# A change to a kernel

A Trainium2 kernel in raw Bass. Each change is traced through the code before it is run; then its result is given, and at the end why.

## The inputs

From the reference program:

~~~python
D_MODEL = 1024
BATCH = 1
SEQ = 1024
DEPTH = 1
DEC_BATCH = 8
DEC_SEQ = 8
PAST_LEN = 8192
PAGE_SIZE = 128
EPS = 1e-6
CONV_W = 4
LRU_WIDTH = D_MODEL
LRU_BLOCKS = 16
LRU_BLOCK = LRU_WIDTH // LRU_BLOCKS
LRU_C = 8.0
GLA_HEADS = 4
GLA_DK = D_MODEL // (2 * GLA_HEADS)
GLA_DV = D_MODEL // GLA_HEADS
GLA_RANK = 16
GLA_TAU = 16.0
GLA_CHUNK = 64
SSD_HEADS = 16
SSD_HEADDIM = D_MODEL // SSD_HEADS
SSD_WIDTH = SSD_HEADS * SSD_HEADDIM
SSD_GROUPS = 2
SSD_STATE = 64
SSD_CHUNK = 64
SSD_CONV_CH = SSD_WIDTH + 2 * SSD_GROUPS * SSD_STATE
MEM_TOKENS = 256
XA_HEADS = 4
XA_HD = D_MODEL // XA_HEADS
D_FF = 256 * (-(-(8 * D_MODEL) // (3 * 256)))
N_BRANCH = 3
IN_SIZES = (LRU_WIDTH, LRU_WIDTH,
            GLA_HEADS * GLA_DK, GLA_HEADS * GLA_DK, GLA_HEADS * GLA_DV, GLA_HEADS * GLA_DV, GLA_RANK,
            SSD_WIDTH, SSD_CONV_CH, SSD_HEADS,
            N_BRANCH * D_MODEL)
N_IN = sum(IN_SIZES)
kernel_name = 'hybrid_lru_gla_ssd_decoder_step'
~~~

The reference program's inputs, by name, type and shape:

~~~text
x_prompt: float32 [1, 1024, 1024]
x_sample: float32 [8, 8, 1024]
mem_prompt: float32 [1, 256, 1024]
state_lru_h: float32 [1, 8, 1024]
state_lru_conv: float32 [1, 8, 3, 1024]
state_gla_S: float32 [1, 8, 4, 128, 256]
state_ssd_h: float32 [1, 8, 16, 64, 64]
state_ssd_conv: float32 [1, 8, 3, 1280]
cache_mem_k: float32 [1, 8, 256, 4, 256]
cache_mem_v: float32 [1, 8, 256, 4, 256]
norm_mix: float32 [1, 1024]
w_in: float32 [1, 1024, 10528]
lru_conv_w: float32 [1, 4, 1024]
lru_conv_b: float32 [1, 1024]
lru_wa: float32 [1, 16, 64, 64]
lru_ba: float32 [1, 1024]
lru_wx: float32 [1, 16, 64, 64]
lru_bx: float32 [1, 1024]
lru_lambda: float32 [1, 1024]
w_lru_out: float32 [1, 1024, 1024]
gla_w_alpha: float32 [1, 16, 512]
gla_b_alpha: float32 [1, 512]
gla_norm: float32 [1, 256]
w_gla_out: float32 [1, 1024, 1024]
ssd_conv_w: float32 [1, 4, 1280]
ssd_conv_b: float32 [1, 1280]
ssd_dt_bias: float32 [1, 16]
ssd_a_log: float32 [1, 16]
ssd_d: float32 [1, 16]
ssd_norm: float32 [1, 1024]
w_ssd_out: float32 [1, 1024, 1024]
w_mix_out: float32 [1, 1024, 1024]
norm_xattn: float32 [1, 1024]
norm_mem: float32 [1, 1024]
w_xq: float32 [1, 1024, 1024]
w_xk: float32 [1, 1024, 1024]
w_xv: float32 [1, 1024, 1024]
w_xo: float32 [1, 1024, 1024]
norm_ffn: float32 [1, 1024]
w_ffn_gate: float32 [1, 1024, 2816]
w_ffn_up: float32 [1, 1024, 2816]
w_ffn_down: float32 [1, 2816, 1024]
norm_final: float32 [1024]
~~~

## The kernel

This version passes the check below. Parts that the changes do not touch are left out, as marked.

~~~python
from contextlib import ExitStack
import concourse.bass as bass
from concourse import mybir
F32 = mybir.dt.float32
F32R = mybir.dt.float32r
ALU = mybir.AluOpType
ACT = mybir.ActivationFunctionType
AX_X = mybir.AxisListType.X
P = 128
D = 1024
DT = D // P
LP = 1024
NB = 8
LS = 8
TS = NB * LS
T = LP + TS
TT = LP // P
# ... lines 18 to 26 left out
XH, XD = 4, 256
# ... lines 28 to 36 left out
R_NMIX, R_NX, R_NFFN, R_NFIN, R_NMEM, R_NSSD, R_GLA, NROW = 40, 41, 42, 43, 44, 45, 46, 47
Q_CONV, Q_CW, Q_CB, QROW = 0, 24, 28, 29
def plan():
    w, jobs = [], ["pk0", "pk1"] + [f"xt{c}" for c in range(TT + 1)]
    def use(tiles, *names):
        jobs.extend(names)
        if len(tiles) == 2 and len(w) % SLOTS == SLOTS - 1:
            tiles = tiles[::-1]
        w.extend((*tile, names[-1]) for tile in tiles)
# ... lines 46 to 49 left out
    for t in range(DT):
        use([("in", C_LX + t * P)], f"lx{t}")
        use([("in", C_LG + t * P)], f"lg{t}")
        jobs.extend([f"lr{t}", f"li{t}"])
    jobs.append("lt")
# ... lines 55 to 57 left out
    for h in range(GH):
        jobs.append(f"ga{h}")
# ... lines 60 to 62 left out
        jobs.append(f"gt{h}")
        for v in range(2):
            use([("in", C_R + h * DV + v * P)], f"gr{h}_{v}")
        jobs.extend(f"go{h}_{c}" for c in range(TT + 1))
    out_jobs(1, "gla_out")
    jobs.append("dtt")
    for t in range(CT):
        use([("in", C_XBC + t * P)], f"sx{t}")
        if t:
            jobs.append(f"st{t - 1}")
    for t in range(DT):
# ... lines 74 to 87 stand in the diff
        if t in (4, 5):
            jobs.append(f"mt{t - 4}")
    for t in range(DT):
        use([("xk", t * P)], f"mk{t}")
        if t == 1:
            jobs.append("xn")
        if t == 6:
            jobs.append("kt0")
    for t in range(DT):
        use([("xv", t * P)], f"mv{t}")
        if t == 1:
            jobs.append("kt1")
        if t == 3:
            jobs.append("vt0")
    jobs.append("vt1")
    for t in range(DT):
        use([("xq", t * P)], f"xq{t}")
    jobs.append("xs0")
    for c in range(TT + 1):
        if c + 1 < TT:
            jobs.append(f"xs{c + 1}")
        if c == TT:
            jobs.append(f"xs{c}")
        jobs.extend([f"xp{c}", f"xv{c}"])
    for t in range(DT):
        use([("xo", t * P)], f"xo{t}")
    jobs.append("fn")
# ... lines 115 to 120 left out
    jobs.extend(f"yt{c}" for c in range(TT + 1))
    return w, jobs
# ... lines 123 to 128 left out
def build(nc, ins, outs, stop=99):
    I, O = ins, outs
    ctx = ExitStack()
    with ctx:
        def sb(name, shape, dt=F32):
            return ctx.enter_context(nc.sbuf_tensor(name, shape, dt))
        def sem(name):
            return ctx.enter_context(nc.semaphore(name))
# ... lines 137 to 140 left out
        HALF = 4 * DT * T
        Hh = at("Hh", [P, DT, T], F32R, 0)
        Hl = at("Hl", [P, DT, T], F32R, HALF)
        Yh = at("Yh", [P, DT, T], F32R, 2 * HALF)
        Yl = at("Yl", [P, DT, T], F32R, 3 * HALF)
# ... lines 146 to 159 left out
        ones = sb("ones", [P, P])
# ... lines 161 to 167 left out
        YT = sb("YT", [P, T // 2])
        rmask = YT[:].bitcast(mybir.dt.bfloat16)
        PV = sb("PV", [P, DT, NROW])
# ... lines 171 to 174 left out
        NSC = sb("NSC", [P, DT])
        LAM = sb("LAM", [P, 4, DT])
        EPSC = sb("EPSC", [P, 1])
        ST = sb("ST", [P, 48])
        def wk(i, n=WT, off=0):
            return WK[:, i * WT + off:i * WT + off + n]
        PS = ctx.enter_context(nc.psum_tensor("PS", [P, 2, 3, 512], F32))
        PM = ctx.enter_context(nc.psum_tensor("PM", [P, 2, 512], F32))
        DTK = wk(7, 288).rearrange("p (s c h) -> p s c h", s=2, c=TT + 1)
        H_ssd = wk(7, 512, 288)
        CBM = wk(7, 256, 800)
        DBC = wk(7, SH, 1056)
        DTB, ALOG = wk(7, SH, 1072), wk(7, SH, 1088)
        DAB = wk(6, 128, D)
# ... lines 189 to 192 left out
        def EC(c):
            return wk(4, 32, D + 48 * (c % 2))
        def WJ(c):
# ... lines 196 to 201 stand in the diff
            if g == 0:
                return Ylf[0:n, :, c * P:c * P + n]
            return wk(6)[0:n, 0:8 * n].rearrange("p (h i) -> p h i", h=8)
# ... lines 205 to 231 left out
        z_scr = nc.dram_tensor("z_scr", ((TT + 1) * P, D), F32, kind="Internal").ap()
# ... lines 233 to 247 left out
        def ready(eng, name):
            n = JOB[name]
            eng.wait_ge(ps_ready[n % 2], n // 2 + 1)
        def read(eng, name):
            n = JOB[name]
            eng.wait_ge(ps_free[n % 2], n // 2 + 1)
        def free_set(eng, name):
            n = JOB[name]
            if n >= 2:
                eng.wait_ge(ps_free[n % 2], n // 2)
        def branch_done(eng, b):
# ... lines 259 to 262 left out
            else:
                eng.wait_ge(S("sy_lo"), 2 * (TT + 1))
        def sum_stored(eng, b, t):
            eng.wait_ge(S(f"m_put{t % 2}"), 16 * (b * DT // 2 + t // 2 + 1))
        def pset(name):
            return PS[:, JOB[name] % 2]
        def done(ins, name):
            ins.then_inc(ps_ready[JOB[name] % 2], 1)
        def freed(ins, name):
            ins.then_inc(ps_free[JOB[name] % 2], 1)
        n_stores = [0]
        sems = {}
        def S(name):
            if name not in sems:
                sems[name] = sem(name)
            return sems[name]
        def seqs(ap):
            return ap[:, LP:T].rearrange("p (b l) -> p b l", b=NB)
        def bc(ap, n):
            return ap.unsqueeze(2).broadcast_to([ap.shape[0], ap.shape[1], n])
        def mid(ap, n):
            return ap.unsqueeze(1).broadcast_to([ap.shape[0], n, ap.shape[1]])
# ... lines 285 to 304 left out
            def link(ins):
                chain[0] += 1
                ins.then_inc(masks, 1)
                pool.wait_ge(masks, chain[0])
# ... lines 309 to 383 left out
        def _(pe):
# ... lines 385 to 409 left out
            def turn(out, in_, n):
                return pe.transpose(out, in_, ident[0:n, 0:n])
# ... lines 412 to 462 left out
            for h in range(GH):
# ... lines 464 to 502 left out
                for c in range(TT + 1):
# ... lines 504 to 506 left out
                    free_set(pe, name)
                    cols = slice(c * P, c * P + n)
                    pe.matmul(pset(name)[0:n, 1, 0:n], KT[:, cols], QT[:, cols], start=True, stop=True)\
                        .then_inc(S("att"), 1)
                    if c < TT:
                        for i in range(2):
# ... lines 513 to 515 left out
                            pe.matmul(PM[:, 0, 0:256] if i == 0 else pset(name)[:, 2, 0:256],
# ... lines 517 to 532 left out
                    else:
# ... lines 534 to 537 left out
                        for b in range(NB):
                            e = h * 24 + 16 + b
                            pe.wait_ge(S("s_upd"), e - 1)
                            pe.matmul(PM[:, 0, 0:256] if b % 2 == 0 else pset(name)[:, 2, 0:256], KEm[:, b, :], V[0:TS, c, :],
# ... lines 542 to 554 left out
            bT, cT = wk(0), wk(1)
            b_tok = wk(2).rearrange("p (c n) -> p c n", c=TT + 1)
            pe.wait_ge(S("dt_in"), 64)
            free_set(pe, "dtt")
            for c in range(TT + 1):
                n = P if c < TT else TS
                mm = turn(pset("dtt")[0:n, 0, c * SH:(c + 1) * SH], wk(6)[0:SH, c * P:c * P + n], SH)
            done(mm, "dtt")
            def turn_tile(name, src):
                free_set(pe, name)
                for c in range(TT + 1):
                    n = P if c < TT else TS
                    mm = turn(pset(name)[0:n, c // 4, (c % 4) * P:(c % 4 + 1) * P], src[:, c * P:c * P + n], P)
                done(mm, name)
            for t in range(CT):
                done(project(f"sx{t}", FIRST_W["in", C_XBC + t * P], Hh, Hl), f"sx{t}")
                if t:
                    pe.wait_ge(S("s_act"), t)
                    turn_tile(f"st{t - 1}", wk(4) if t - 1 < DT else bT)
            for t in range(DT + 1):
# ... lines 575 to 579 left out
                else:
                    free_set(pe, "qt")
                    pe.wait_ge(S("sconv"), CT)
                    for k in range(CT):
                        mm = turn(pset("qt")[0:27, k // 4, (k % 4) * P:(k % 4 + 1) * P], CQ[:, k, :], P)
                    done(mm, "qt")
            def sums(c):
                n = P if c < TT else TS
                cols = slice(c * P, c * P + n)
                le, gt = (m_le, m_gt) if c < TT else (s_le, s_gt)
                da = DTK[0:n, 1, c, :]
                if c == 0:
                    pe.wait_ge(S("s_act"), CT)
                    pe.wait_ge(S("dt_done"), 1)
                    read(pe, f"st{CT - 2}")
# ... lines 595 to 611 stand in the diff
                name = f"ss{q}"
                pe.wait_ge(S("r"), q + 1)
                free_set(pe, name)
                m = 512 // n
                for i in range(8 // m):
                    mm = pe.matmul(pset(name)[0:n, i, :].rearrange("p (h i) -> p h i", i=n), gt[:],
                                   RM(q)[:, i * m:(i + 1) * m], start=True, stop=True)
                done(mm, name)
            def products(q):
                c, g = divmod(q, 2)
                n = P if c < TT else TS
                cols = slice(c * P, c * P + n)
                name = f"sy{q}"
                pe.wait_ge(S("m"), q + 1)
                pe.wait_ge(S("xdt"), q + 1)
                free_set(pe, name)
                ps = pset(name)
                if c < TT:
                    if q >= 2:
                        read(pe, f"sy{q - 2}")
                    else:
                        pe.wait_ge(S("h_zero"), 1)
                    pe.matmul(ps[0:n, 1, :], cT[64 * g:64 * g + 64, cols], H_ssd[64 * g:64 * g + 64],
                              start=True, stop=True)
                    pe.matmul(ps[64 * g:64 * g + 64, 2, :].rearrange("p (k w) -> p k w", k=4),
                              b_tok[0:n, c, 64 * g:64 * g + 64], XW(q), start=True, stop=True)
                for h in range(8):
                    mm = pe.matmul(ps[0:n, 0, h * HD:(h + 1) * HD], RM(q)[:, h], XDT(q)[:, h // 2, h % 2],
                                   start=True, stop=True)
# ... lines 641 to 661 stand in the diff
                mm = turn(pset("po")[:, 0, k * P:(k + 1) * P], H_ssd[:, k * P:(k + 1) * P], P)
            done(mm, "po")
# ... lines 664 to 669 stand in the diff
                pe.wait_ge(S(f"h_in{b % 2}"), 16 * 2 * (b // 2 + 1))
                free_set(pe, name)
                for k in range(4):
                    mm = turn(pset(name)[:, 0, k * P:(k + 1) * P], wk(0, P, b % 2 * 512 + k * P), P)
                done(mm, name)
            turn_state(0)
            for b in range(NB):
                name = f"ub{b}"
                pe.wait_ge(S("bm"), b + 1)
                free_set(pe, name)
# ... lines 680 to 686 left out
                for g in range(2):
                    mm = pe.matmul(PM[0:TS, g, :], CZ[64 * g:64 * g + 64, b, :],
# ... lines 689 to 691 left out
                read(pe, f"ub{b}")
                free_set(pe, name)
                for k in range(4):
# ... lines 695 to 705 stand in the diff
                return
            def sum_squares(i, k):
                pe.wait_ge(S("nrm_sq"), i * DT + k + 1)
                for c in range(TT + 1):
                    n = P if c < TT else TS
                    mm = pe.matmul(PM[0:n, 0, c:c + 1], wk(4 + k % 2)[:, c * P:c * P + n], ones[:, 0:1],
                                   start=(k == 0 and c == 0), stop=(k == DT - 1), skip_group_check=True)
                mm.then_inc(S("nrm_mm"), 1)
            def spread(i, name):
                pe.wait_ge(S("nrm_rs"), i + 1)
                free_set(pe, name)
                for c in range(TT + 1):
                    n = P if c < TT else TS
                    mm = pe.matmul(pset(name)[:, c // 3, c % 3 * P:c % 3 * P + n],
                                   ST[0:n, c:c + 1].broadcast_to([n, P]), ident[0:n, 0:n], start=True, stop=True)
                done(mm, name)
            def turn_memory(i):
                name = f"mt{i}"
                pe.wait_ge(S("mem_scaled"), 2)
                free_set(pe, name)
                for k in range(DT):
                    mm = turn(pset(name)[:, k // 4, k % 4 * P:(k % 4 + 1) * P], MV[:, i, k * P:(k + 1) * P], P)
                done(mm, name)
            def project_memory(name, w):
                pe.wait_ge(w_split, w + 1)
                free_set(pe, name)
# ... lines 732 to 736 left out
            def turn_kv(name, src, last):
                read(pe, last)
                free_set(pe, name)
                for m in range(2):
                    for t in range(4):
                        mm = turn(pset(name)[:, m, t * P:(t + 1) * P], src[:, t, m * P:(m + 1) * P], P)
# ... lines 743 to 777 left out
            def scores(c):
                name = f"xs{c}"
                free_set(pe, name)
# ... lines 781 to 789 left out
            def turn_probs(c):
# ... lines 791 to 793 left out
                free_set(pe, name)
                for k in range(DT):
                    mm = turn(pset(name)[:, k // 4, k % 4 * P:k % 4 * P + n], Pr(c)[0:n, k * P:(k + 1) * P], n)
                done(mm, name)
            def attend(c):
                name = f"xv{c}"
                read(pe, f"xp{c}")
                free_set(pe, name)
# ... lines 802 to 894 left out
        def _(act):
            chain = [0]
            def link(ins):
                chain[0] += 1
                ins.then_inc(act_chain, 1)
                act.wait_ge(act_chain, chain[0])
# ... lines 901 to 967 left out
            for c in range(TT + 1):
# ... lines 969 to 972 left out
                link(act.activation(wk(5 + c % 2)[0:n, 0:D], wk(3 + c % 2)[0:n, 0:D], ACT.Square,
                                    accum_out=ST[0:n, c:c + 1]))
                act.wait_ge(S("eps"), 1)
                act.activation(ST[0:n, c:c + 1], ST[0:n, c:c + 1], ACT.Sqrt, bias=EPSC[0:n],
                               scale=1.0 / D).then_inc(S("x_std"), 1)
# ... lines 978 to 987 left out
            act.activation(LAM[:, 0], LAM[:, 0], ACT.Exp, scale=-1.0).then_inc(S("lam_exp"), 1)
# ... lines 989 to 991 left out
            for t in range(DT):
# ... lines 993 to 1007 left out
                act.activation(wk(6)[:, 0:T], wk(5)[:, 0:T], ACT.Square).then_inc(S("g_sq"), 1)
                if t == 0:
                    act.wait_ge(S("sc"), 1)
                all_groups(f"lr{t}", wk(2), ACT.Tanh, bias=SC[:, t, 1:2], scale=0.5)
                link(act.activation(wk(3)[:, 0:T], wk(2)[:, 0:T], ACT.Tanh, bias=SC[:, t, 0:1], scale=SC[:, t, 0:1]))
                act.activation(wk(2)[:, 0:T], wk(2)[:, 0:T], ACT.Exp, bias=NSC[:, t:t + 1],
                               scale=NSC[:, t:t + 1]).then_inc(S("a"), 1)
                all_groups(f"li{t}", wk(4), ACT.Tanh, bias=SC[:, t, 2:3], scale=0.5)
                act.wait_ge(S("g_inner"), t + 1)
                act.activation(wk(6)[:, 0:T], wk(6)[:, 0:T], ACT.Tanh, scale=GELU_C).then_inc(S("g_tanh"), 1)
                act.wait_ge(S("u_var"), t + 1)
                act.activation(wk(3)[:, 0:T], wk(3)[:, 0:T], ACT.Sqrt, scale=0.25).then_inc(S("u_mult"), 1)
                act.wait_ge(S("y"), t + 1)
                act.activation(Yh[:, t], wk(5)[:, 0:T], ACT.Copy).then_inc(S("y_hi"), 1)
# ... lines 1022 to 1056 left out
            for h in range(GH):
# ... lines 1058 to 1075 left out
                act.activation(A[3], A[1], ACT.Exp, scale=1.0 / 16).then_inc(S("gl_exp"), 1)
                act.wait_ge(S("gl_d"), h + 1)
                act.activation(A[0], A[0], ACT.Exp, scale=-1.0 / 16).then_inc(S("gl_ed"), 1)
# ... lines 1079 to 1103 left out
                for c in range(TT + 1):
# ... lines 1105 to 1119 left out
                    st = ST[0:n, 24 + q % 2:25 + q % 2]
                    link(act.activation(on(c)[0:n], pset(name)[0:n, 0, 0:DV], ACT.Square, accum_out=st))
                    act.activation(st, st, ACT.Sqrt, bias=EPSC[0:n], scale=1.0 / DV).then_inc(S("g_std"), 1)
# ... lines 1123 to 1126 left out
                for v in range(2):
                    act.activation(Yh[:, 2 * h + v], RS[v], ACT.Copy).then_inc(S("gy_hi"), 1)
            branch_done(act, 1)
            act.dma_start(wk(6)[0:SH, 0:T], dt_scr).then_inc(S("dt_in"), 16)
            act.dma_start(DTB, I["ssd_dt_bias"].broadcast_to([P, SH])).then_inc(S("dt_in"), 16)
            act.dma_start(ALOG, I["ssd_a_log"].broadcast_to([P, SH])).then_inc(S("dt_in"), 16)
            act.dma_start(DBC, I["ssd_d"].broadcast_to([P, SH])).then_inc(S("dt_in"), 16)
# ... lines 1134 to 1141 left out
            act.activation(DT0, DT0, ACT.Exp, scale=-1.0).then_inc(S("dt_exp"), 1)
# ... lines 1143 to 1150 left out
            def copy_turned(name, dst, scale=1.0):
                ready(act, name)
                act.activation(dst[:, 0:8].rearrange("p (a c) n -> p a (c n)", a=2), pset(name)[:, 0:2, :],
                               ACT.Copy, scale=scale)
                freed(act.activation(dst[0:TS, 8], pset(name)[0:TS, 2, 0:P], ACT.Copy, scale=scale), name)
# ... lines 1156 to 1160 left out
            def put_x(t):
                if t < DT:
# ... lines 1163 to 1165 left out
                    copy_turned(f"st{t}", dst, 0.5)
                    put_turned(f"st{t}", dst, x_scr, t, "x_put")
                else:
                    copy_turned(f"st{t}", b_tok)
            for t in range(CT):
# ... lines 1171 to 1182 left out
                act.activation(wk(5)[:, 0:T], wk(4)[:, 0:T], ACT.Tanh, scale=0.5).then_inc(S("s_th"), 1)
            def put_z(t):
# ... lines 1185 to 1188 left out
                put_turned(f"zt{t}", dst, z_scr, t, f"z_put{t % 2}")
            act.wait_ge(S("s_act"), CT)
            act.wait_ge(S("x_put"), 32 * DT)
            for t in range(DT):
# ... lines 1193 to 1196 left out
                for g, (t0, n) in enumerate(GROUPS):
                    ins = act.activation(wk(3 + t % 2)[:, t0:t0 + n], pset(name)[:, g, 0:n], ACT.Tanh, scale=0.5)
# ... lines 1199 to 1203 left out
                tails = [wk(7, 768, 288)[0:27], YT[0:27, 0:512]]
# ... lines 1205 to 1209 left out
                for tail, cols in zip(tails, (slice(0, 768), slice(768, SCC))):
                    store(O["p_ssd_conv"][0, 0, :, cols], tail[0:3])
                    store(O["s_ssd_conv"][0].rearrange("b k f -> (b k) f")[:, cols], tail[3:27])
            put_z(DT - 1)
            for i in range(2):
                act.wait_ge(S(f"z_put{i}"), 32 * 4)
            act.wait_ge(stored, 16 * n_stores[0])
# ... lines 1217 to 1223 stand in the diff
                half = slice(g * 512, (g + 1) * 512)
                act.dma_start(wk(3)[0:n, half], x_scr[c * P:c * P + n, half]).then_inc(S(f"xs_in{g}"), 16)
            def state_in(b):
                src = I["state_ssd_h"][0, b].rearrange("(g k h) p n -> g (h p) k n", g=2, k=4)
                dst = wk(0, 512, b % 2 * 512).rearrange("p (k g n) -> p k g n", k=4, g=2)
                for g in range(2):
                    act.dma_start(dst[:, :, g], src[g]).then_inc(S(f"h_in{b % 2}"), 16)
# ... lines 1231 to 1235 left out
            def exp_sums(c):
                n = P if c < TT else TS
                m = 16 if c < TT else 128
                act.wait_ge(S("sums"), c + 1)
                act.activation(EC(c)[0:n], PM[0:n, 0, 0:32], ACT.Exp)
                act.activation(EL(c), PM[:, 0, 32:32 + m], ACT.Exp).then_inc(S("sc_exp"), 1)
            def exp_decays(q):
                n = P if q < 2 * TT else TS
                name = f"ss{q}"
                m = 512 // n
                ready(act, name)
                for i in range(8 // m):
# ... lines 1248 to 1284 stand in the diff
            n_stores[0] += 2
            state_out(O["p_ssd_h"][0, 0], wk(2, 512), stored)
            SO = [wk(6, 512, 512), wk(4, 512, 512)]
            def copy_state(b):
                name = f"si{b}"
                ready(act, name)
                if b + 2 < NB:
                    state_in(b + 2)
# ... lines 1293 to 1298 left out
            for b in range(NB + 1):
                if b < NB:
                    copy_state(b)
                if b:
                    name = f"uc{b - 1}"
                    ready(act, name)
                    if b >= 3:
                        act.wait_ge(S(f"h_put{(b - 1) % 2}"), 32 * ((b - 1) // 2))
                    freed(act.activation(SO[(b - 1) % 2], pset(name)[:, 0, :], ACT.Copy), name)
                    read(act, name)
                    state_out(O["s_ssd_h"][0, b - 1], SO[(b - 1) % 2], S(f"h_put{(b - 1) % 2}"))
            act.wait_ge(S("si_mm"), NB)
            act.activation(YI[0][0:TS], PM[0:TS, 0, :], ACT.Copy)
            act.activation(YI[1][0:TS], PM[0:TS, 1, :], ACT.Copy).then_inc(S("yi"), 1)
# ... lines 1313 to 1321 stand in the diff
                return
            for t in range(DT - 2, DT):
                sum_stored(act, 2, t)
# ... lines 1325 to 1328 left out
            def load_xt(t):
                cols = slice(t * P, (t + 1) * P)
                act.dma_start(XT[:, t % 2, 0:TT], I["x_prompt"][0, :, cols].rearrange("(c p) f -> p c f", p=P))\
                    .then_inc(S(f"xt_in{t % 2}"), 16)
                act.dma_start(XT[0:TS, t % 2, TT], I["x_sample"].rearrange("b l f -> (b l) f")[:, cols])\
# ... lines 1334 to 1341 left out
            def square(i, k):
                if k >= 2:
                    act.wait_ge(S("nrm_mm"), i * DT + k - 1)
                act.activation(wk(4 + k % 2)[:, 0:T], X[:, k], ACT.Square).then_inc(S("nrm_sq"), 1)
            def roots(i):
                act.wait_ge(S("nrm_mm"), (i + 1) * DT)
                act.activation(ST[:, 0:TT], PM[:, 0, 0:TT], ACT.Sqrt, bias=EPSC[:], scale=1.0 / D)
                act.activation(ST[0:TS, TT:TT + 1], PM[0:TS, 0, TT:TT + 1], ACT.Sqrt, bias=EPSC[0:TS], scale=1.0 / D)\
# ... lines 1350 to 1359 left out
            for t in range(DT):
# ... lines 1361 to 1364 left out
                if t == 1:
                    act.wait_ge(S("mem_in"), 16)
                    for i in range(2):
                        link(act.activation(wk(i)[:, 0:D], MV[:, i], ACT.Square, accum_out=ST[:, 30 + i:31 + i]))
                    act.activation(ST[:, 30:32], ST[:, 30:32], ACT.Sqrt, bias=EPSC[:], scale=1.0 / D)\
# ... lines 1370 to 1411 left out
            def probs(c):
# ... lines 1413 to 1417 left out
                for h in range(XH):
                    ins = act.activation(Pr(c)[0:n, h * M:(h + 1) * M], pset(name)[0:n, h // 2, h % 2 * M:(h % 2 + 1) * M],
                                         ACT.Exp, bias=ST[0:n, 32 + 4 * (c % 2) + h:33 + 4 * (c % 2) + h],
                                         scale=XD ** -0.5,
                                         accum_out=ST[0:n, 40 + 4 * (c % 2) + h:41 + 4 * (c % 2) + h])
# ... lines 1423 to 1492 left out
            for c in range(TT + 1):
# ... lines 1494 to 1498 left out
                freed(act.activation(wk(c % 2)[0:n, 0:D], pset(name)[0:n, 0:2].rearrange("p a c -> p (a c)"), ACT.Copy,
                                     scale=ST[0:n, c:c + 1]), name)
# ... lines 1501 to 1507 left out
        def _(dve):
            chain = [0]
            def link(ins):
                chain[0] += 1
                ins.then_inc(dve_chain, 1)
                dve.wait_ge(dve_chain, chain[0])
            def stt(out, in0, scalar, in1, op0, op1):
                return dve.scalar_tensor_tensor(out=out, in0=in0, scalar=scalar, in1=in1, op0=op0, op1=op1)
            MUL, ADD, SUB = ALU.mult, ALU.add, ALU.subtract
# ... lines 1517 to 1552 left out
            def lo_x(c):
                n = P if c < TT else TS
                dve.wait_ge(S("h_hi"), c + 1)
                dve.tensor_tensor(Hl[:, :, c * P:c * P + n], wk(7)[:, 0:DT * n].rearrange("p (k t) -> p k t", k=DT),
                                  Hh[:, :, c * P:c * P + n].bitcast(F32), SUB).then_inc(S("h_lo"), 1)
# ... lines 1558 to 1593 left out
            dve.tensor_scalar(SC[:, :, 1:3], PV[:, :, R_BA:R_BX + 1], 0.5, None, MUL).then_inc(S("sc"), 1)
# ... lines 1595 to 1599 left out
            for t in range(DT):
# ... lines 1601 to 1609 left out
                stt(TZ, U, 1.0, TZ, ADD, MUL).then_inc(S("u_var"), 1)
# ... lines 1611 to 1623 left out
                stt(G, GP, 0.5, U, MUL, MUL).then_inc(S("y"), 1)
# ... lines 1625 to 1636 left out
            dve.tensor_scalar(LAM[:, 3, 0:GH], PV[:, 0:GH, R_GLA], -1.0, None, MUL).then_inc(S("nb"), 1)
            def chunks(ap, size):
                return ap.rearrange("p (a c) -> p a c", c=size)
            for h in range(GH):
# ... lines 1641 to 1678 left out
                for v in range(2):
                    name = f"gr{h}_{v}"
                    dve.wait_ge(S("gr_th"), 2 * h + v + 1)
                    for g, (t0, n) in enumerate(GROUPS):
                        ins = stt(RS[v][:, t0:t0 + n], RS[v][:, t0:t0 + n], 1.0, pset(name)[:, g, 0:n], ADD, MUL)
                    freed(ins, name)
                    read(dve, name)
                    link(dve.tensor_scalar(RS[v], RS[v], PV[:, 4 + v, R_GLA:R_GLA + 1], 0.5, MUL, MUL))
                read(dve, f"gt{h}")
                dve.tensor_tensor(KEm, mid(KEt[0:TS, 8], NB), bc(seqcol[:], DK), MUL).then_inc(S("kem"), 1)
                def gate_o(c):
# ... lines 1690 to 1693 left out
                    dve.tensor_tensor(r, PM[:, 1, 0:256].rearrange("p (v t) -> p v t", v=2)[:, :, 0:n],
                                      r, MUL).then_inc(S("ymul"), 1)
                def update(e, part, b=None):
# ... lines 1697 to 1699 left out
                    stt(new, old, ST[:, i:i + 1], part, MUL, ADD)\
                        .then_inc(S("s_upd"), 1)
                    dve.wait_ge(S("s_upd"), e + 1)
                for c in range(TT + 1):
# ... lines 1704 to 1709 left out
                    if c < TT:
                        if c:
                            ready(dve, f"go{h}_{c - 1}")
                        update(24 * h + 2 * c, PM[:, 0, 0:256])
                        dve.wait_ge(S("inter"), h * TT + c + 1)
                        update(24 * h + 2 * c + 1, pset(name)[:, 2, 0:256])
                    else:
                        for b in range(NB):
# ... lines 1718 to 1720 left out
                            update(24 * h + 16 + b, PM[:, 0, 0:256] if b % 2 == 0 else pset(name)[:, 2, 0:256], b)
                    dve.wait_ge(S("g_std"), q + 1)
                    st = ST[0:n, 24 + q % 2:25 + q % 2]
                    link(dve.reciprocal(st, st))
                    freed(dve.tensor_scalar(on(c)[0:n], pset(name)[0:n, 0, 0:DV], st, None, MUL), name)
# ... lines 1726 to 1728 left out
                for v in range(2):
                    dve.wait_ge(S("gy_hi"), 2 * h + v + 1)
                    ins = dve.tensor_tensor(Yl[:, 2 * h + v], RS[v], Yh[:, 2 * h + v].bitcast(F32), SUB)
# ... lines 1732 to 1749 left out
            link(stt(dt, tl[2], 2.0, tl[1], MUL, ADD))
# ... lines 1751 to 1760 left out
            for t in range(CT):
                read(dve, f"sx{t}")
                if 1 <= t <= DT:
                    ready(dve, f"st{t - 1}")
# ... lines 1765 to 1769 left out
                ins = stt(wk(4)[:, 0:T], wk(5)[:, 0:T], 1.0, wk(4)[:, 0:T], ADD, MUL)
# ... lines 1771 to 1774 left out
            for t in range(DT):
                name = f"sz{t}"
                dve.wait_ge(S("z_th"), t + 1)
                zt = wk(3 + t % 2)
# ... lines 1779 to 1785 stand in the diff
                return ap.rearrange("p (h d) -> p h d", d=HD)
            def tile_sums(c):
                n = P if c < TT else TS
                le = m_le if c < TT else s_le
# ... lines 1790 to 1796 stand in the diff
                n = P if c < TT else TS
                le = m_le if c < TT else s_le
                dve.tensor_tensor(RM(q), bc(DTK[0:n, 1, c, 8 * g:8 * g + 8], n), mid(le[:], 8), MUL)\
                    .then_inc(S("r"), 1)
            def matrices(q):
                c, g = divmod(q, 2)
                n = P if c < TT else TS
                dve.wait_ge(S("cbm"), c + 1)
                read(dve, f"ss{q}")
                dve.tensor_tensor(RM(q), RM(q), mid(CBM[0:n, g * P:g * P + n], 8), MUL).then_inc(S("m"), 1)
# ... lines 1807 to 1810 left out
            def outputs(q):
                c, g = divmod(q, 2)
                n = P if c < TT else TS
                hs = slice(8 * g, 8 * g + 8)
# ... lines 1815 to 1821 stand in the diff
                if c < TT:
                    kept = mark(dve.tensor_tensor(heads(st), heads(st), bc(EL(c)[64 * g:64 * g + 64, hs], HD), MUL))
                dve.wait_ge(dve_chain, y_state)
                y_sum = mark(dve.tensor_tensor(y, y, ps[0:n, 0, :], ADD))
                if c < TT:
                    dve.wait_ge(dve_chain, kept)
                    freed(dve.tensor_tensor(st, st, ps[64 * g:64 * g + 64, 2, :], ADD), name)
# ... lines 1829 to 1831 left out
                if c < TT:
                    ins.then_inc(S("x_used"), 1)
                    dve.wait_ge(S("x_used"), q + 1)
# ... lines 1835 to 1864 stand in the diff
            ins.then_inc(S("dab"), 1)
            decay_steps(0)
# ... lines 1867 to 1882 stand in the diff
                if b >= 2:
                    ready(dve, f"ub{b - 2}")
                    ready(dve, f"uc{b - 2}")
# ... lines 1886 to 1894 left out
                ready(dve, f"ub{b}")
                freed(dve.tensor_tensor(new, new, pset(f"ub{b}")[:, 0, :], ADD), f"ub{b}")
            q = 2 * TT
# ... lines 1898 to 1912 stand in the diff
                return
            for k in range(DT):
                dve.wait_ge(S("mi_hi"), k + 1)
                dve.tensor_tensor(Hl[:, k], wk(k)[:, 0:T], Hh[:, k].bitcast(F32), SUB).then_inc(S("mi_lo"), 1)
# ... lines 1917 to 1924 left out
            for i in range(2):
# ... lines 1926 to 1929 left out
                for a in range(2):
                    ins = dve.tensor_tensor(wk(7, 512, a * 512).rearrange("p (k m) -> p k m", k=4),
                                            pset(name)[:, a, :].rearrange("p (k m) -> p k m", k=4),
                                            PV[:, 4 * a:4 * a + 4, R_NMEM:R_NMEM + 1].broadcast_to([P, 4, P]), MUL)
# ... lines 1934 to 1938 left out
                dve.tensor_tensor(MNl[:, :, i * P:(i + 1) * P], wk(7, D).rearrange("p (k m) -> p k m", k=DT),
                                  MNh[:, :, i * P:(i + 1) * P].bitcast(F32), SUB).then_inc(S("mem_lo"), 1)
            inverses(0)
            read(dve, "xn")
            for k in range(DT):
# ... lines 1944 to 1946 left out
                link(stt(dst, X[:, k], PV[:, k, R_NX:R_NX + 1], wk(6)[:, 0:T], MUL, MUL))
                link(dve.tensor_copy(Hh[:, k], dst))
                dve.tensor_tensor(Hl[:, k], dst, Hh[:, k].bitcast(F32), SUB).then_inc(S("nrm_lo"), 1)
# ... lines 1950 to 1959 left out
            def probs(c):
                n = P if c < TT else TS
                read(dve, f"xs{c}")
                sums = ST[0:n, 40 + 4 * (c % 2):44 + 4 * (c % 2)]
                link(dve.reciprocal(sums, sums))
                p = Pr(c)[0:n].rearrange("p (h m) -> p h m", h=XH)
                dve.tensor_tensor(p, p, bc(sums, M), MUL).then_inc(S("x_p"), 1)
            def outputs(c):
# ... lines 1968 to 1970 left out
                for a in range(2):
                    cols = slice(c * P, c * P + n)
                    ins = dve.tensor_tensor(Hl[:, 4 * a:4 * a + 4, cols],
                                            pset(name)[:, a, :].rearrange("p (k t) -> p k t", k=4)[:, :, 0:n],
                                            Hh[:, 4 * a:4 * a + 4, cols].bitcast(F32), SUB)
# ... lines 1976 to 2000 left out
            for k in range(DT + 1):
                if k < DT:
                    if k >= 2:
                        dve.wait_ge(S("nrm_lo"), DT + k - 1)
                    stt(wk(4 + k % 2)[:, 0:T], X[:, k], PV[:, k, R_NFFN:R_NFFN + 1], wk(6)[:, 0:T], MUL, MUL)\
# ... lines 2006 to 2010 left out
            def gain(t):
                dve.wait_ge(S("nrm_sq"), 2 * DT + t + 1)
                dve.tensor_scalar(X[:, t], X[:, t], PV[:, t, R_NFIN:R_NFIN + 1], None, MUL).then_inc(S("gained"), 1)
            for c in range(FC + 1):
                for i in range(2 if c < FC else 0):
# ... lines 2016 to 2032 left out
                    dve.tensor_tensor(Fl[:, c % 2, i], h, Fh[:, c % 2, i].bitcast(F32), SUB).then_inc(S("f_lo"), 1)
# ... lines 2034 to 2057 left out
    ins = {name: nc.dram_tensor(f"in_{name}", arrays[f"in_{name}"].shape, F32, kind="ExternalInput").ap()
           for name in _INS}
# ... lines 2060 to 2063 left out
~~~

## The check

Each version is built for the chip and then run in the instruction-level simulator with its race detector on. The run must end, and the outputs must be finite and agree with the reference within bounds. A version can fail by a data race, a semaphore race, a deadlock, NaN or inf, wrong values, a read of memory that it has not written, or a refusal by the build. The simulator fills memory that was never written with NaN and refuses most reads of bytes that still belong to an earlier tile.

## Change 1, to the kernel above

~~~diff
--- before.py
+++ after.py
@@ -74,14 +74,14 @@
         use([("in", C_Z + t * P)], f"sz{t}")
         jobs.append(f"zt{t - 1}" if t else "qt")
     jobs.append(f"zt{DT - 1}")
-    jobs.append("ss0")
+    jobs.extend(["ss0", "ss1"])
     for q in range(2 * TT):
-        jobs.extend([f"sy{q}"] + ([f"ss{q + 1}"] if q + 1 < 2 * TT else []) + [f"sn{q}"])
+        jobs.extend([f"sy{q}"] + ([f"ss{q + 2}"] if q + 2 < 2 * TT else []))
     jobs.extend(["po", "si0"])
     for b in range(NB):
         jobs.extend([f"ub{b}"] + ([f"si{b + 1}"] if b + 1 < NB else []) + [f"uc{b}"])
     q = 2 * TT
-    jobs.extend([f"ss{q}", f"sy{q}", f"ss{q + 1}", f"sn{q}", f"sy{q + 1}", f"sn{q + 1}"])
+    jobs.extend([f"ss{q}", f"ss{q + 1}", f"sy{q}", f"sy{q + 1}"])
     out_jobs(2, "ssd_out")
     for t in range(DT):
         use([("mix", t * P)], f"mx{t}")
@@ -196,6 +196,8 @@
             return wk(4, 16, D + 48 * (c % 2) + 32)
         def EL(c):
             return wk(4, 16, D + 96 + 16 * (c % 2)) if c < TT else wk(3, 128, D)
+        def YZ(q):
+            return wk(4, 512, q % 2 * 512)[0:P if q < 2 * TT else TS]
         def RM(q):
             c, g = divmod(q, 2)
             n = P if c < TT else TS
@@ -595,17 +597,20 @@
                 else:
                     pe.wait_ge(S("sc_exp"), c)
                     pe.wait_ge(S("cbm"), c)
+                def c_dot_b(g):
+                    return pe.matmul(PM[0:n, 0, 160 + g * P:160 + g * P + n], bT[64 * g:64 * g + 64, cols],
+                                     cT[64 * g:64 * g + 64, cols], start=True, stop=True)
+                c_dot_b(0)
                 pe.matmul(PM[0:n, 0, 0:16], le[:], da, start=True, stop=True)
                 pe.matmul(PM[0:n, 0, 16:32], gt[:], da, start=True, stop=True)
                 if c < TT:
-                    pe.matmul(PM[:, 0, 32:48], ones[:], da, start=True, stop=True)
+                    pe.matmul(PM[:, 0, 32:48], ones[:], da, start=True, stop=True).then_inc(S("cb0"), 1)
                 else:
                     pe.wait_ge(S("dab"), 1)
-                    pe.matmul(PM[:, 0, 32:160], ones[0:n], DAB[0:n], start=True, stop=True)
-                for g in range(2):
-                    mm = pe.matmul(PM[0:n, g, 256:256 + n], bT[64 * g:64 * g + 64, cols], cT[64 * g:64 * g + 64, cols],
-                                   start=True, stop=True)
-                mm.then_inc(S("sums"), 1)
+                    pe.matmul(PM[:, 0, 32:160], ones[0:n], DAB[0:n], start=True, stop=True)\
+                        .then_inc(S("cb0"), 1)
+                pe.wait_ge(S("cb0"), c + 1)
+                c_dot_b(1).then_inc(S("sums"), 1)
             def decays(q):
                 n = P if q < 2 * TT else TS
                 gt = m_gt if q < 2 * TT else s_gt
@@ -641,21 +646,24 @@
                 done(mm, name)
             def turn_y(q):
                 n = P if q < 2 * TT else TS
-                name = f"sn{q}"
                 pe.wait_ge(S("y_norm"), q + 1)
-                free_set(pe, name)
+                if q:
+                    pe.wait_ge(S("sy_lo"), q)
                 for k in range(4):
-                    mm = turn(pset(name)[:, 0, k * P:k * P + n], wk(4)[0:n, 512 + k * P:512 + (k + 1) * P], n)
-                done(mm, name)
+                    mm = turn(PM[:, 1, k * P:k * P + n], YZ(q)[:, k * P:(k + 1) * P], n)
+                mm.then_inc(S("y_turned"), 1)
             sums(0)
             decays(0)
+            decays(1)
             for q in range(2 * TT):
                 if q % 2 == 0:
                     sums(q // 2 + 1)
                 products(q)
-                if q + 1 < 2 * TT:
-                    decays(q + 1)
-                turn_y(q)
+                if q:
+                    turn_y(q - 1)
+                if q + 2 < 2 * TT:
+                    decays(q + 2)
+            turn_y(2 * TT - 1)
             read(pe, f"sy{2 * TT - 1}")
             free_set(pe, "po")
             for k in range(4):
@@ -664,6 +672,7 @@
             pe.wait_ge(S("cz"), 1)
             pe.wait_ge(S("sc_exp"), TT + 1)
             pe.wait_ge(S("cbm"), TT + 1)
+            pe.wait_ge(S("sy_lo"), 2 * TT)
             pe.wait_ge(S("wx2"), 2)
             def turn_state(b):
                 name = f"si{b}"
@@ -695,11 +704,12 @@
                     mm = turn(pset(name)[:, 0, k * P:(k + 1) * P], wk(2, P, b % 2 * 512 + k * P), P)
                 done(mm, name)
             q = 2 * TT
+            pe.wait_ge(S("yi"), 1)
             decays(q)
+            decays(q + 1)
             products(q)
-            decays(q + 1)
+            products(q + 1)
             turn_y(q)
-            products(q + 1)
             turn_y(q + 1)
             out_jobs(2, "ssd_out")
             if stop < 4:
@@ -1217,7 +1227,9 @@
             def load_z(q):
                 c, g = divmod(q, 2)
                 n = P if c < TT else TS
-                act.dma_start(wk(4)[0:n, 0:512], z_scr[c * P:c * P + n, g * 512:(g + 1) * 512]).then_inc(S("z_in"), 16)
+                if q >= 2:
+                    act.wait_ge(S("y_turned"), q - 1)
+                act.dma_start(YZ(q), z_scr[c * P:c * P + n, g * 512:(g + 1) * 512]).then_inc(S(f"z_in{q % 2}"), 16)
             def load_xs(q):
                 c, g = divmod(q, 2)
                 n = P if c < TT else TS
@@ -1248,37 +1260,41 @@
                     ins = act.activation(RM(q)[:, i * m:(i + 1) * m],
                                          pset(name)[0:n, i, :].rearrange("p (h i) -> p h i", i=n), ACT.Exp)
                 freed(ins, name)
-            def square_y(q):
+            def roots_y(q):
                 n = P if q < 2 * TT else TS
                 act.wait_ge(S("y_gated"), q + 1)
                 st = ST[0:n, 28 + q % 2:29 + q % 2]
-                link(act.activation(wk(4)[0:n, 0:512], wk(4)[0:n, 512:1024], ACT.Square, scale=0.5, accum_out=st))
+                link(act.activation(YT[0:n, 0:512], YZ(q), ACT.Square, scale=0.5, accum_out=st))
                 act.activation(st, st, ACT.Sqrt, bias=EPSC[0:n], scale=1.0 / 512).then_inc(S("y_std"), 1)
-                if q + 1 < 2 * (TT + 1):
-                    load_z(q + 1)
             def hi_y(q):
                 c, g = divmod(q, 2)
                 n = P if c < TT else TS
-                read(act, f"sn{q}")
-                act.activation(Yh[:, 4 * g:4 * g + 4, c * P:c * P + n],
-                               YT[:, 0:4 * n].rearrange("p (k t) -> p k t", k=4), ACT.Copy).then_inc(S("sy_hi"), 1)
+                act.wait_ge(S("y_turned"), q + 1)
+                for k in range(4):
+                    ins = act.activation(Yh[:, 4 * g + k, c * P:c * P + n], PM[:, 1, k * P:k * P + n], ACT.Copy,
+                                         scale=PV[:, 4 * g + k, R_NSSD:R_NSSD + 1])
+                ins.then_inc(S("sy_hi"), 1)
             load_z(0)
+            load_z(1)
             load_xs(0)
             load_xs(1)
             exp_sums(0)
             exp_decays(0)
+            exp_decays(1)
             for q in range(2 * TT):
-                if q + 1 < 2 * TT:
-                    exp_decays(q + 1)
+                if q % 2 == 0:
+                    exp_sums(q // 2 + 1)
+                if q:
+                    hi_y(q - 1)
+                    load_z(q + 1)
+                if q + 2 < 2 * TT:
+                    exp_decays(q + 2)
                 act.wait_ge(S("x_used"), q + 1)
                 load_xs(q + 2)
-                square_y(q)
-                if q % 2 == 0:
-                    exp_sums(q // 2 + 1)
-                if q == 2 * TT - 1:
-                    for b in range(2):
-                        state_in(b)
-                hi_y(q)
+                roots_y(q)
+            for b in range(2):
+                state_in(b)
+            hi_y(2 * TT - 1)
             ready(act, "po")
             freed(act.activation(wk(2, 512), pset("po")[:, 0, :], ACT.Copy), "po")
             read(act, "po")
@@ -1313,9 +1329,12 @@
             q = 2 * TT
             exp_decays(q)
             exp_decays(q + 1)
-            square_y(q)
+            for i in range(2):
+                act.wait_ge(S(f"h_put{i}"), 32 * 4)
+            load_z(q + 1)
+            roots_y(q)
+            roots_y(q + 1)
             hi_y(q)
-            square_y(q + 1)
             hi_y(q + 1)
             out_jobs(2)
             if stop < 4:
@@ -1779,7 +1798,7 @@
                 for g, (t0, n) in enumerate(GROUPS):
                     ins = stt(zt[:, t0:t0 + n], zt[:, t0:t0 + n], 1.0, pset(name)[:, g, 0:n], ADD, MUL)
                 freed(ins, name)
-            dve.wait_ge(S("z_in"), 16)
+            dve.wait_ge(S("z_in0"), 16)
             dve.memset(H_ssd, 0.0).then_inc(S("h_zero"), 1)
             dve.wait_ge(S("h_zero"), 1)
             def heads(ap):
@@ -1790,7 +1809,7 @@
                 dve.wait_ge(S("sc_exp"), c + 1)
                 dve.tensor_tensor(WJ(c)[0:n], EC(c)[0:n, 16:32], DTK[0:n, 0, c, :], MUL).then_inc(S("wj"), 1)
                 for g in range(2):
-                    ins = dve.tensor_tensor(CBM[0:n, g * P:g * P + n], PM[0:n, g, 256:256 + n], le[:], MUL)
+                    ins = dve.tensor_tensor(CBM[0:n, g * P:g * P + n], PM[0:n, 0, 160 + g * P:160 + g * P + n], le[:], MUL)
                 ins.then_inc(S("cbm"), 1)
             def decay_steps(q):
                 c, g = divmod(q, 2)
@@ -1815,7 +1834,7 @@
                 name = f"sy{q}"
                 ready(dve, name)
                 ps = pset(name)
-                y = wk(4)[0:n, 512:1024]
+                y = YT[0:n, 0:512]
                 src = ps[0:n, 1, :] if c < TT else YI[g][0:n]
                 y_state = mark(dve.tensor_tensor(heads(y), heads(src), bc(EC(c)[0:n, hs], HD), MUL))
                 st = H_ssd[64 * g:64 * g + 64]
@@ -1835,30 +1854,23 @@
                 else:
                     freed(ins, name)
                     read(dve, name)
-                dve.wait_ge(S("z_in"), 16 * (q + 1))
-                dve.tensor_tensor(y, y, wk(4)[0:n, 0:512], MUL).then_inc(S("y_gated"), 1)
+                dve.wait_ge(S(f"z_in{q % 2}"), 16 * (q // 2 + 1))
+                dve.tensor_tensor(YZ(q), y, YZ(q), MUL).then_inc(S("y_gated"), 1)
             def scale_y(q):
                 n = P if q < 2 * TT else TS
                 dve.wait_ge(S("y_std"), q + 1)
-                y = wk(4)[0:n, 512:1024]
                 sc = ST[0:n, 28 + q % 2:29 + q % 2]
                 link(dve.reciprocal(sc, sc))
-                dve.tensor_scalar(y, y, sc, 0.5, MUL, MUL).then_inc(S("y_norm"), 1)
+                dve.tensor_scalar(YZ(q), YZ(q), sc, 0.5, MUL, MUL).then_inc(S("y_norm"), 1)
             def split_y(q):
                 c, g = divmod(q, 2)
                 n = P if c < TT else TS
-                name = f"sn{q}"
-                ready(dve, name)
-                if q:
-                    dve.wait_ge(S("sy_lo"), q)
-                yt = YT[:, 0:4 * n].rearrange("p (k t) -> p k t", k=4)
-                freed(dve.tensor_tensor(yt, pset(name)[:, 0, :].rearrange("p (k t) -> p k t", k=4)[:, :, 0:n],
-                                        PV[:, 4 * g:4 * g + 4, R_NSSD:R_NSSD + 1].broadcast_to([P, 4, n]), MUL),
-                      name)
                 dve.wait_ge(S("sy_hi"), q + 1)
                 cols = slice(c * P, c * P + n)
-                dve.tensor_tensor(Yl[:, 4 * g:4 * g + 4, cols], yt, Yh[:, 4 * g:4 * g + 4, cols].bitcast(F32),
-                                  SUB).then_inc(S("sy_lo"), 1)
+                for k in range(4 * g, 4 * g + 4):
+                    ins = stt(Yl[:, k, cols], PM[:, 1, k % 4 * P:k % 4 * P + n], PV[:, k, R_NSSD:R_NSSD + 1],
+                              Yh[:, k, cols].bitcast(F32), MUL, SUB)
+                ins.then_inc(S("sy_lo"), 1)
             for b in range(NB):
                 ins = dve.tensor_scalar(DAB[0:TS, b * SH:(b + 1) * SH], DTK[0:TS, 1, TT, :], seqcol[:, b:b + 1],
                                         None, MUL)
@@ -1867,16 +1879,22 @@
             tile_sums(0)
             decay_steps(1)
             matrices(0)
+            matrices(1)
             for q in range(2 * TT):
+                ready(dve, f"sy{q}")
+                if q + 2 < 2 * TT:
+                    decay_steps(q + 2)
+                if q:
+                    dve.wait_ge(S("y_std"), q)
                 outputs(q)
-                if q + 1 < 2 * TT:
-                    matrices(q + 1)
-                scale_y(q)
                 if q % 2 == 0:
                     tile_sums(q // 2 + 1)
                 if q + 2 < 2 * TT:
-                    decay_steps(q + 2)
-                split_y(q)
+                    matrices(q + 2)
+                if q:
+                    split_y(q - 1)
+                scale_y(q)
+            split_y(2 * TT - 1)
             dve.tensor_tensor(CZ, mid(wk(1)[:, LP:T], NB), seqm[:], MUL).then_inc(S("cz"), 1)
             decay_steps(2 * TT)
             for b in range(NB):
@@ -1898,15 +1916,13 @@
             matrices(q)
             dve.wait_ge(S("si_mm"), NB)
             decay_steps(q + 1)
-            for i in range(2):
-                dve.wait_ge(S(f"h_put{i}"), 32 * 4)
+            matrices(q + 1)
             dve.wait_ge(S("yi"), 1)
             outputs(q)
-            matrices(q + 1)
             scale_y(q)
-            split_y(q)
             outputs(q + 1)
             scale_y(q + 1)
+            split_y(q)
             split_y(q + 1)
             out_jobs(2)
             if stop < 4:
~~~

### Trace

1. Hunks in order.
- Plan: `sn` jobs go; the order becomes ss0, ss1, then sy q, ss(q+2); set parity changes.
- `YZ(q)`: wk(4) columns 0:512 or 512:1024 by q % 2.
- PE `sums`: C·B moves to PM bank 0, columns 160:416; new semaphore `cb0`.
- `turn_y` writes PM bank 1; waits `y_norm`, `sy_lo`; increments `y_turned`. Loop reordered.
- PE: `sy_lo` >= 16 before the state phase, `yi` before the tail.
- ACT: `load_z` into YZ with `z_in0/1`; `roots_y` writes Square output to YT; `hi_y` reads PM bank 1; `state_in` moves; `h_put` waits move to ACT.
- DVE: `y` is YT[0:n, 0:512]; `split_y` reads PM bank 1; loop reordered; `h_put` waits removed.

2. Job sets. With ss0 at index N: ss1 N+1, sy q at N+2+2q, ss(q+2) at N+3+2q for q up to 13, sy14 N+30, sy15 N+31. The two-back job of sy q is sy(q-1) (ss0 for q=0), of ss(q+2) is ss(q+1) (ss1 for ss2), of sy15 is ss15, of po is sy14. PE issues products and decays in plan order, and each set has one job open, so the `ps_ready`/`ps_free` counts stay ordered. Tail: ss16, ss17, sy16, sy17 alternate correctly.

3. Deadlock, trip 0. PE: sums(1) needs `sc_exp` 1 and `cbm` 1, both in the preambles. products(0) needs `m` 1. decays(2) needs `r` 3, from decay_steps(2) after `ready(sy0)`. ACT: exp_sums(1), exp_decays(2), `x_used` 1, roots_y(0). DVE: outputs(0), tile_sums(1), matrices(2) (needs `cbm` 2 and ss2 read), scale_y(0). All are met.
Trip 1. PE products(1), turn_y(0) needs `y_norm` 1, given by DVE at the end of trip 0. ACT hi_y(0), load_z(2) needs `y_turned` 1. DVE split_y(0) needs `sy_hi` 1. Trip 2: sums(2) needs `cbm` 2; turn_y(1) needs `sy_lo` 1 from DVE trip 1. ACT exp_sums(2) precedes hi_y(1) and depends only on sums(2). Trip 15: turn_y(15) needs `y_norm` 16, `sy_lo` 15, both in DVE trip 15. No cycle appears. The `xdt` producer is left out.

4. RM(q). decay_steps(q+2) overwrites RM(q) after `ready(dve, f"sy{q}")`, which is incremented by the last matmul of products(q). The Trainium skill (PSUM — Partial Sum Buffer) states that matmuls start and complete in program order, so every RM read is complete. matrices(q+2) follows `read(dve, ss)`. This closes.

5. PM bank 0, two row tiles. c_dot_b(0) uses rows 0:64, c_dot_b(1) rows 64:128, same bank; the same page warns that different row tiles in one bank collide. `pe.wait_ge(S("cb0"), c + 1)` follows an increment on the last matmul before it, so c_dot_b(1) starts after c_dot_b(0) ends. Columns 32:160 (c=8), 160:288 and 288:416 are disjoint and under 512. ACT reads after `sums`, DVE after `sc_exp`, the next sums after both. Ordered.

6. WJ, EC, EL, CBM double use. exp_sums(c+1) writes EC slot (c+1)%2 in ACT trip 2c, last read by outputs(2c-1); ACT waited `x_used` >= 2c in trip 2c-1. tile_sums(c+1) rewrites CBM after matrices(2c+1), which incremented `m`; between them on DVE lies `link` in scale_y or, for c=0, `mark` waits. Covered by DVE's own later waits.

7. PM bank 1. turn_y(q) waits `sy_lo` >= q; split_y(q-1) waited `sy_hi` >= q; hi_y waits `y_turned`. PE, ACT and DVE take turns. The state-phase write to PM[0:TS, g] follows `sy_lo` 16; the tail turn_y(16) follows `yi` 1, set by ACT's last PM read. Closed.

8. YZ. load_z(q+1) waits `y_turned` >= q, so turn_y(q-1) has read that slot; that followed scale_y(q-1), which followed roots_y. `z_in{q%2}` target 16·(q//2+1): q=16 gives 144 on z_in0, nine loads. One DMA per semaphore is in flight. Fine inside the loop.

9. YZ against SO. `SO = [wk(6, 512, 512), wk(4, 512, 512)]`, so SO[1] is the odd YZ slot. load_z(16), issued in trip 15, goes to slot 0 and does not touch it. SO[1] is first written after uc1, which PE issues after turn_y(15) and `sy_lo` 16. load_z(17) follows `h_put1` >= 128. DVE writes YZ(17) only after `z_in1` 144. The removed DVE `h_put` waits are replaced for this slot. SO[0] in wk(6) 512:1024 against RM(17) = wk(6)[0:64, 0:512]: no overlap.

10. YT in the loop. roots_y(q) writes YT after `y_gated` q+1, the last DVE read of y. outputs(q+1) writes YT after `dve.wait_ge(S("y_std"), q)` with that trip's q, and scale_y(q) also waited. The Square completes before Sqrt by `link`. Ordered. The first write of YT, in outputs(0), against the `tails` store from YT: `z_in0` 16 follows ACT's `stored` wait.

11. YT in the tail. DVE: outputs(16), scale_y(16) (waits `y_std` 17), outputs(17), scale_y(17). outputs(16) follows scale_y(15), `y_std` 16. ACT roots_y(17) waits `y_gated` 18. No overlap. ST slots 28/29: roots_y(q+2) writes after `y_gated` q+3, issued after scale_y(q) on DVE with chain waits between.

12. Yl against RM for g=0: `Ylf[0:n, :, c*P:c*P+n]`. split_y(2c) writes Yl[:, 0:4, cols] and split_y(2c+1) Yl[:, 4:8, cols] after products(2c) read RM there; DVE waited `ready(sy)`. RM(2c+2) uses the next column block. Tail: split_y(16) after sy16 and sy17 are ready. Closed.

13. state_in(0), (1) write wk(0), which holds bT. They follow ACT's roots_y(15); exp_sums(8) in trip 14 waited `sums` 9, the last bT read. Does a state-phase matmul read bT? Only through `bm`/b_tok as far as printed; the rest is left out. load_xs(q+2) keeps its `x_used` wait; the XDT and XW producer is left out.

14. Operands. Activation Copy with a [P,1] pointer scale writing F32R from PSUM: the `yt` copy uses the same Copy-with-pointer form; `stt` has one PSUM input, and Yh and PV both start at partition 0. Values: hi = round(x·gain), lo = x·gain − hi; y·z then scaled, as before. PM bank 1 reads cover only columns 0:n of each k block, all written by the turns. out_jobs(2) waits `sy_lo` 18, reached.

15. Weighing. No fault was found. The riskiest new access is load_z(17) over SO[1], closed by `act.wait_ge(S(f"h_put{i}"), 32 * 4)`, with the bank-0 row-tile pair closed by the `cb0` wait. Remaining risk lies in left-out lines and same-engine ordering. The forecast is a pass.

Verdict before the run: it passes the check (chance of passing: 66 in 100).

### Result

The version passed the check.

## Why change 1 passed

A near version failed with a data race:

~~~text
PsumBankConflict: PSUM bank conflict (core 0): PE WRITE(PM) and the earlier PE WRITE(PM) both use PSUM bank 6, partitions 0-31, and nothing orders them: the earlier instruction is PE instruction #7615 and engine PE is only synchronized with PE instructions through #7596. PSUM collision: two Tensor Engine matmuls from different row tiles (stationary operands at SBUF partitions 0 and 64, tiling mode 64x128) write the same PSUM bank quadrant (partitions 0-127 and 0-127) without ordering. The PE array runs different row tiles of one tiling mode concurrently; on trn2 this is NRT error 1004 (PSUM_COLLISION) at 4 or more fp32 columns per matmul and silently wrong sums at 1-2 columns.
[cut]
~~~

From that version to this one:

~~~diff
--- before.py
+++ after.py
@@ -605,8 +605,10 @@
                 pe.matmul(PM[0:n, 0, 16:32], gt[:], da, start=True, stop=True)
                 if c < TT:
-                    pe.matmul(PM[:, 0, 32:48], ones[:], da, start=True, stop=True)
+                    pe.matmul(PM[:, 0, 32:48], ones[:], da, start=True, stop=True).then_inc(S("cb0"), 1)
                 else:
                     pe.wait_ge(S("dab"), 1)
-                    pe.matmul(PM[:, 0, 32:160], ones[0:n], DAB[0:n], start=True, stop=True)
+                    pe.matmul(PM[:, 0, 32:160], ones[0:n], DAB[0:n], start=True, stop=True)\
+                        .then_inc(S("cb0"), 1)
+                pe.wait_ge(S("cb0"), c + 1)
                 c_dot_b(1).then_inc(S("sums"), 1)
             def decays(q):
~~~

The tightest place is PE's `sums`. The passing kernel wrote the two C·B products to `PM[0:n, g, 256:256 + n]`, one bank per g, and that kept them apart. The change frees bank 1 for `turn_y` and puts both in bank 0, at columns 160:288 and 288:416 for n = 128. `c_dot_b(0)` takes its stationary operand `bT` from partitions 0:64 and `c_dot_b(1)` from 64:128, so they are different row tiles.

The deciding rule is in the Trainium skill, "PSUM — Partial Sum Buffer": different row tiles may not write one bank at the same time, whatever the columns, and software must order them. The message agrees.

This version attaches `.then_inc(S("cb0"), 1)` to the last sums matmul and runs `pe.wait_ge(S("cb0"), c + 1)` before `c_dot_b(1)`. That page states that matmuls complete in program order and that an attached increment fires on completion, so `c_dot_b(0)` has ended. The count is one per call, 1 to 9.

The near version lacks these lines; for the race detector, the three matmuls between the pair ordered nothing. Its message names PE writes to PM in bank 6 with stationary operands at partitions 0 and 64. PS holds 2 × 3 = 6 of the 8 banks, so PM has banks 6 and 7 and bank 6 is `PM[:, 0]`. The added lines order `c_dot_b(1)` after `c_dot_b(0)` and the fault is gone, so this is the pair. A run on a chip: not run.

The trace in hindsight. Step 5 decided it.

Step 4 is false at "decay_steps(q+2) overwrites RM(q)" for even q: with g = 0, RM is a column block of `Ylf` chosen by c, so RM(q+2) is the next block, as step 12 says. Only for odd q do both lie in `wk(6)`, and there the `ready` wait is needed.

The precedent that step 14 needs for a Copy with a pointer scale is printed: ACT's last Copy, in its loop over c, has `scale=ST[0:n, c:c + 1]`. The line that names its job is left out.

Steps 3, 6, 12 and 13 rested on left-out lines (`xdt`, `mark`, the shape of `Ylf`, readers of bT). The simulator pass settles these doubts and the operand question for the check only.

To carry over. When a change moves two matmul outputs into one PSUM bank, compare the start partitions of their stationary operands; different row tiles of one tiling mode that write the same bank quadrant must be ordered, even with disjoint columns, for example by a wait on an increment attached to the earlier matmul or to a later one that precedes the wait.
